# A change to a kernel

A Trainium2 kernel in Tile. Each change is traced through the code before it is run; then its result is given, and at the end why.

## The inputs

From the reference program:

~~~python
D_MODEL = 1024
BATCH = 1
SEQ = 256
DEPTH = 2
GRID_W = 64
CTX_LEN = 256
ATT_HEADS = 8
ATT_HEAD_DIM = 64
ATT_QK_DIM = ATT_HEADS * 2 * ATT_HEAD_DIM
ATT_V_DIM = ATT_HEADS * 2 * ATT_HEAD_DIM
Q_BLOCK = 128
ROPE_BASE = 10000.0
ROPE_PAIRS = ATT_HEAD_DIM // 4
SSD_D_INNER = 2 * D_MODEL
SSD_HEAD_DIM = 64
SSD_HEADS = SSD_D_INNER // SSD_HEAD_DIM
SSD_GROUPS = 8
SSD_STATE = 128
SSD_CONV = 5
SSD_CHUNK = 128
SSD_CONV_DIM = SSD_D_INNER + 2 * SSD_GROUPS * SSD_STATE
D_FF = 4 * D_MODEL
N_BRANCH = 2
N_MOD = 6
IN_DIM = 2 * ATT_QK_DIM + ATT_V_DIM + SSD_D_INNER + SSD_CONV_DIM + 2 * SSD_HEADS + N_BRANCH * D_MODEL
kernel_name = 'hybrid_diffattn_ssd_dit_trunk'
~~~

The reference program's inputs, by name, type and shape:

~~~text
x: float32 [1, 256, 1024]
c: float32 [1, 1024]
ctx: float32 [1, 256, 1024]
c_ctx: float32 [1024]
ada_w: float32 [2, 1024, 6144]
ada_b: float32 [2, 6144]
norm_mix_g: float32 [2, 1024]
w_in: float32 [2, 1024, 11328]
conv_w: float32 [2, 5, 4096]
conv_b: float32 [2, 4096]
dt_bias_f: float32 [2, 32]
dt_bias_b: float32 [2, 32]
a_log_f: float32 [2, 32]
a_log_b: float32 [2, 32]
ssd_d: float32 [2, 32]
ssd_norm_g: float32 [2, 2048]
lambda_q1: float32 [2, 64]
lambda_k1: float32 [2, 64]
lambda_q2: float32 [2, 64]
lambda_k2: float32 [2, 64]
attn_subln_g: float32 [2, 128]
w_attn_o: float32 [2, 1024, 1024]
w_ssd_o: float32 [2, 2048, 1024]
w_out: float32 [2, 1024, 1024]
norm_mlp_g: float32 [2, 1024]
w_mlp1: float32 [2, 1024, 4096]
w_mlp2: float32 [2, 4096, 1024]
final_norm_g: float32 [1024]
~~~

## The kernel

This version passes the check below. Parts that the changes do not touch are left out, as marked.

~~~python
import math
from contextlib import ExitStack
import numpy as np
import concourse.bass as bass
import concourse.tile as tile
from concourse import mybir
from concourse._compat import with_exitstack
F32 = mybir.dt.float32
F32R = mybir.dt.float32r
BF16 = mybir.dt.bfloat16
I32 = mybir.dt.int32
AF = mybir.ActivationFunctionType
ALU = mybir.AluOpType
AX = mybir.AxisListType
PSUM = bass.MemoryType.PSUM
DRAM = bass.MemoryType.DRAM
P = 128
D = 1024
KD = D // P
SEQ = 256
TOK = 512
NT = 4
DEPTH = 2
G = 8
HPG = 4
HD = 64
KF = 4
NV = 8 + 8 + 16 + 160 + 32 + 16 + 1 + 48
VB = 272
@with_exitstack
def trunk(ctx, tc, x_in, c_in, ada_w, wt, wb, pv, rows, consts, fin_g, out):
    nc = tc.nc
    V, A, PE, GP = nc.vector, nc.scalar, nc.tensor, nc.gpsimd
    pool = lambda name, bufs=1, **kw: ctx.enter_context(tc.tile_pool(name=name, bufs=bufs, **kw))
# ... lines 35 to 39 left out
    pp = pool("pp", bufs=3, space=PSUM)
    pm = pool("pm", bufs=5, space=PSUM)
    onecol = cp.tile([P, 1], F32, name="onecol")
    V.memset(onecol, 1.0)
    cact_d = dp.tile([P, 2, D], F32, name="cact_d")
    modcs = []
    for l in range(DEPTH):
        modcs.append(cp.tile([P, 48, 2], F32, name=f"modc{l}"))
    def S_tile(i, n=TOK):
        return sp.tile([P, n], F32, tag=f"S{i}", name=f"S{i}")
    def raw_tile(src, n):
        raw = wp.tile([P, n], F32, tag="raw", name="raw", bufs=4)
        nc.sync.dma_start(raw, src)
        return raw
    def load_w(src, n=D, eng=None):
        raw = raw_tile(src, n)
        hi = wp.tile([P, n], F32R, tag="whi", name="whi", bufs=3)
        A.copy(hi, raw)
        lo = wp.tile([P, n], F32R, tag="wlo", name="wlo", bufs=2)
        (eng or GP).tensor_sub(lo, raw, hi.bitcast(F32))
        return hi, lo
    def mm3(ps, w, xs, cols, first=True, last=True):
        hi, lo = w
        c = slice(*cols)
        nk = len(xs)
        for k, (xh, xl) in enumerate(xs):
            ks = slice(k * P, (k + 1) * P)
            PE.matmul(ps[:, c], lhsT=hi[:, ks], rhs=xh[:, c], start=first and k == 0, stop=False)
            PE.matmul(ps[:, c], lhsT=hi[:, ks], rhs=xl[:, c], start=False, stop=False)
            PE.matmul(ps[:, c], lhsT=lo[:, ks], rhs=xh[:, c], start=False, stop=last and k == nk - 1)
    def rsqrt_small(pl, y, x, shp):
        t = pl.tile(shp, F32, tag="nwt", name="nwt", bufs=2)
        V.tensor_scalar(t.bitcast(I32), x.bitcast(I32), 1, None, op0=ALU.logical_shift_right)
        V.tensor_scalar(y.bitcast(I32), t.bitcast(I32), -1.0, float(0x5F3759DF), op0=ALU.mult, op1=ALU.add)
        V.tensor_scalar(x, x, -0.5, None, op0=ALU.mult)
        for _ in range(3):
            V.tensor_mul(t, y, y)
            V.tensor_mul(t, t, x)
            V.scalar_tensor_tensor(out=y, in0=t, scalar=1.5, in1=y, op0=ALU.add, op1=ALU.mult)
    def rstd_bc(pl, parts, T, scale, eps, table=False):
        nt = T // P
        pss = []
        for t in range(nt):
            pss.append(pm.tile([P, 1], F32, tag="m", name="ps_ss"))
        for i, a in enumerate(parts):
            for t in range(nt):
                PE.matmul(pss[t], lhsT=a[:, t * P:(t + 1) * P], rhs=onecol, start=i == 0, stop=i == len(parts) - 1)
        m = pl.tile([P, nt], F32, tag="nm", name="nm", bufs=2)
        y = pl.tile([P, nt], F32, tag="ny", name="ny", bufs=2)
        for t in range(nt):
            V.tensor_scalar(m[:, t:t + 1], pss[t], scale, eps, op0=ALU.mult, op1=ALU.add)
        if table:
            A.activation(m, m, AF.Sqrt)
            V.reciprocal(y, m)
        else:
            rsqrt_small(pl, y, m, [P, nt])
        pb = pm.tile([P, T], F32, tag="m", name="ps_bc")
        for t in range(nt):
            PE.matmul(pb[:, t * P:(t + 1) * P], lhsT=y[:, t:t + 1].to_broadcast([P, P]), rhs=ident,
                      start=True, stop=True)
        return pb
    def sumsq(pl, accs, src, T, f):
        if f == 0:
            A.activation(accs, src, AF.Square)
            return [accs]
        sq = pl.tile([P, T], F32, tag="sq", name="sq", bufs=2)
        A.activation(sq, src, AF.Square)
        if f == KD - 1:
            return [accs, sq]
        V.tensor_add(accs, accs, sq)
        return [accs]
    def ada(pl, ca, l, tiles, streams, split=(), load=None):
        for f in tiles:
            raw = (load or raw_tile)(ada_w[l, f], D)
            for s in streams:
                junk = pl.tile([P, D], BF16, tag="junk", name="junk", bufs=2)
                if f in split:
                    pr = pl.tile([P, D], F32, tag="prod", name="prod", bufs=2)
                    GP.tensor_mul(pr, raw, ca[:, s, :])
                    A.activation(junk, pr, AF.Copy, scale=0.5, accum_out=modcs[l][:, f, s:s + 1])
                else:
                    V.tensor_tensor_reduce(out=junk, in0=raw, in1=ca[:, s, :], scale=0.5, scalar=0.0,
                                           op0=ALU.mult, op1=ALU.add, accum_out=modcs[l][:, f, s:s + 1])
    def ada_bias(l, f0, f1, ns):
        V.tensor_tensor(modcs[l][:, f0:f1, 0:ns], modcs[l][:, f0:f1, 0:ns],
                        pvs[l][:, 241 + f0:241 + f1].unsqueeze(2).to_broadcast([P, f1 - f0, ns]), op=ALU.add)
    def h_tiles():
        hs = []
        for k in range(KD):
            hi = hp.tile([P, TOK], F32R, tag=f"hh{k}", name=f"hh{k}")
            lo = hp.tile([P, TOK], F32R, tag=f"hl{k}", name=f"hl{k}")
            hs.append((hi, lo))
        return hs
    def make_h(pl, hs, xs, rb, aff, bof, s):
        a, b = s * SEQ, s * SEQ + SEQ
        for k in range(KD):
            t = pl.tile([P, SEQ], F32, tag="ht", name="ht", bufs=4)
            V.tensor_mul(t, xs[k][:, a:b], rb)
            V.tensor_scalar(t, t, aff[:, k, s:s + 1], bof[:, k, s:s + 1], op0=ALU.mult, op1=ALU.add)
            hi, lo = hs[k]
            A.copy(hi[:, a:b], t)
            GP.tensor_sub(lo[:, a:b], t, hi[:, a:b].bitcast(F32))
    npool = ctx.enter_context(tc.tile_pool(name="np", bufs=1))
    cst = cp.tile([P, 8 * P + 544], F32, name="cst")
    ident, Um, Lm, SLm, SUm, ones = (cst[:, i * P:(i + 1) * P] for i in range(6))
    Uc, Lc = cst[:, 6 * P + 544:7 * P + 544], cst[:, 7 * P + 544:8 * P + 544]
    cos = cst[:, 6 * P:6 * P + 256]
    sin = cst[:, 6 * P + 256:6 * P + 512]
    ind = cst[:, 6 * P + 512:6 * P + 544]
    pvs = []
    for l in range(DEPTH):
        pvs.append(cp.tile([P, NV], F32, name=f"pv{l}"))
    fing = cp.tile([P, KD], F32, name="fing")
    def load_consts():
        nc.sync.dma_start(cst, consts)
        for l in range(DEPTH):
            nc.sync.dma_start(pvs[l], pv[l])
        nc.sync.dma_start(fing, fin_g)
    parts = []
    with tc.tile_pool(name="t0", bufs=1) as t0:
        cact = t0.tile([P, 2, D], F32, name="cact")
        nc.sync.dma_start(cact, c_in)
        for s in range(2):
            ct = t0.tile([P, D], F32, tag="ct", name="ct", bufs=2)
            A.activation(ct, cact[:, s, :], AF.Tanh, scale=0.5)
            V.scalar_tensor_tensor(out=cact[:, s, :], in0=ct, scalar=1.0, in1=cact[:, s, :], op0=ALU.add, op1=ALU.mult)
        def early_raw(src, n):
            raw = t0.tile([P, n], F32, tag="eraw", name="eraw", bufs=11)
            nc.sync.dma_start(raw, src)
            return raw
        xs = []
        for f in range(16):
            ada(t0, cact, 0, (f,), (0, 1), split=(0, 2, 5, 7, 10, 12), load=early_raw)
            if 3 <= f < 11:
                k = f - 3
                t = S_tile(k)
                nc.sync.dma_start(t, x_in[:, k, :])
                xs.append(t)
                sq = t0.tile([P, TOK], F32, tag="sq", name="sq", bufs=8)
                A.activation(sq, t, AF.Square)
                parts.append(sq)
            if f == 12:
                load_consts()
                rb = rstd_bc(t0, parts, TOK, 1.0 / D, 1e-6)
                rbs2 = [rb[:, 0:SEQ], rb[:, SEQ:TOK]]
        nc.sync.dma_start(cact_d, cact)
    x_spill = [x_in[:, k, :] for k in range(KD)]
    for l in range(DEPTH):
        full = l < DEPTH - 1
        T = TOK if full else SEQ
        ntq = T // P
        chunks = (2, 3, 0, 1) if full else (0, 1)
        lam_init = 0.8 - 0.6 * math.exp(-0.3 * l)
        widx = [0]
        cnt = [0]
        def alt(n=2):
            cnt[0] += 1
            return V if not full and cnt[0] % n == 0 else GP
        def next_w(eng=None):
            i = widx[0]
            widx[0] += 1
            return load_w(wt[l, i], eng=eng)
        lay = ExitStack()
        lp = lay.enter_context(tc.tile_pool(name=f"lp{l}", bufs=1))
        pvl = pvs[l]
        nmg, nlg, sng = pvl[:, 0:8], pvl[:, 8:16], pvl[:, 16:32]
        cw, cb, dch, subg = pvl[:, 32:192], pvl[:, 192:224], pvl[:, 224:240], pvl[:, 240:241]
        modc = modcs[l]
        if l == 0:
            ada_bias(l, 0, 16, 2)
        aff1 = lp.tile([P, KD, 2], F32, name="aff1")
        V.scalar_tensor_tensor(out=aff1, in0=modc[:, 8:16, :], scalar=1.0,
                               in1=nmg.unsqueeze(2).to_broadcast([P, KD, 2]), op0=ALU.add, op1=ALU.mult)
        with tc.tile_pool(name=f"t1{l}", bufs=1) as t1:
            hs = h_tiles()
            for s in range(2):
                make_h(t1, hs, xs, rbs2[s], aff1, modc[:, 0:8, :], s)
        if l > 0:
            x_spill = []
            for k in range(KD):
                d = dp.tile([P, T], F32, tag=f"xd{k}", name=f"xd{k}")
                nc.sync.dma_start(d, xs[k][:, :T])
                x_spill.append(d)
        ph = ExitStack()
        wk = ph.enter_context(tc.tile_pool(name=f"wk{l}", bufs=1))
        def tmp(tag="th", bufs=2, n=TOK):
            return wk.tile([P, n], F32, tag=tag, name=tag, bufs=bufs)
        rowt = tmp("es", 4)[:, 0:384]
        nc.sync.dma_start(rowt, rows[l])
        lamp = tmp("es", 4)[:, 0:128].rearrange("p (a c) -> p a c", a=2)
        rl = rowt[:, 128:384].rearrange("p (a b c) -> p a b c", a=2, b=2)
        V.tensor_mul(lamp, rl[:, :, 0, :], rl[:, :, 1, :])
        lams = wk.tile([P, 2], F32, name="lams")
        V.tensor_reduce(lams, lamp, axis=AX.X, op=ALU.add)
        A.activation(lams, lams, AF.Exp)
        neglam = wk.tile([P, 1], F32, name="neglam")
        V.scalar_tensor_tensor(out=neglam, in0=lams[:, 1:2], scalar=-lam_init, in1=lams[:, 0:1],
                               op0=ALU.add, op1=ALU.subtract)
        subs = wk.tile([P, 1], F32, name="subs")
        V.tensor_scalar(subs, subg, 1.0 - lam_init, None, op0=ALU.mult)
        u = tmp("yz", 2)[:, :NT * 64].rearrange("p (t h) -> p t h", t=NT)
        vt = [[None, None] for _ in range(NT)]
        KP = ((0, 3), (3, 6), (6, 8))
        order = [(j, (0, 1, 2, 3)) for j in range(4)]
        if l:
            order = [(0, (0, 1)), (1, (0, 1)), (0, (2, 3)), (1, (2, 3))] + order[2:]
        for j, toks_ in order:
            psv = {}
            for t in toks_:
                if t % 2 == 0:
                    ps = pp.tile([P, TOK], F32, tag="pp", name="ps_v")
                else:
                    ps = pm.tile([P, TOK], F32, tag="m", name="ps_v2")
                psv[t] = ps
            for a, b in KP:
                o = j * KD * VB + a * VB
                hi, lo = load_w(wb[l, :, o:o + (b - a) * VB], n=(b - a) * VB, eng=alt())
                for t in toks_:
                    for k in range(a, b):
                        xh, xl = hs[k]
                        r = slice((k - a) * VB, (k - a + 1) * VB)
                        ts_ = slice(t * P, (t + 1) * P)
                        ps = psv[t]
                        PE.matmul(ps[:, :VB], lhsT=xh[:, ts_], rhs=hi[:, r], start=k == 0, stop=False)
                        PE.matmul(ps[:, :VB], lhsT=xl[:, ts_], rhs=hi[:, r], start=False, stop=False)
                        PE.matmul(ps[:, :VB], lhsT=xh[:, ts_], rhs=lo[:, r], start=False, stop=k == KD - 1)
            for t in toks_:
                ps = psv[t]
                if j == 0:
# ... lines 269 to 271 left out
                for half in range(2):
                    if vt[t][half] is None:
                        vt[t][half] = S_tile(2 * t + half)
                    a, b = max(lo_c, half * 512), min(hi_c, half * 512 + 512)
                    if a < b:
                        A.copy(vt[t][half][:, a - half * 512:b - half * 512], ps[:, a - c0:b - c0])
        def t256(tag, bufs):
            return tmp(tag, bufs)[:, :NT * 64].rearrange("p (t h) -> p t h", t=NT)
        dt = t256("aT", 2)
        e = t256("th", 2)
        s2 = t256("yz", 2)
        V.scalar_tensor_tensor(out=e, in0=u, scalar=-1.0, in1=u, op0=ALU.mult, op1=ALU.max)
        A.activation(e, e, AF.Exp, scale=-1.0)
        V.tensor_scalar(s2, e, 2.0, None, op0=ALU.add)
        V.reciprocal(s2, s2)
        V.tensor_mul(e, e, s2)
        V.tensor_mul(s2, e, e)
        V.tensor_scalar(dt, s2, 1.0 / 17.0, 1.0 / 15.0, op0=ALU.mult, op1=ALU.add)
        for q in (13, 11, 9, 7, 5, 3, 1):
            V.tensor_mul(dt, dt, s2)
            V.tensor_scalar(dt, dt, 1.0 / q, None, op0=ALU.add)
        V.tensor_scalar(u, u, 0.0, None, op0=ALU.max)
        V.tensor_scalar(e, e, 2.0, None, op0=ALU.mult)
        V.tensor_mul(dt, dt, e)
        V.tensor_add(dt, dt, u)
        ea = wk.tile([P, 64], F32, name="ea")
        A.activation(ea, rowt[:, 64:128], AF.Exp)
        V.tensor_scalar(ea, ea, -1.0, None, op0=ALU.mult)
        dta = t256("aT", 2)
        V.tensor_mul(dta, dt, ea.unsqueeze(1).to_broadcast([P, NT, 64]))
        ecs = wk.tile([P, NT, 64], F32, name="ecs")
        wst = wk.tile([P, NT, 64], F32, name="wst")
        cdec = wk.tile([P, NT, 64], F32, name="cdec")
        for dst, mf, mb in ((ecs, Um, Lm), (wst, SLm, SUm), (cdec, ones, ones)):
            ps = pm.tile([P, NT, 64], F32, tag="m", name="ps_cs")
# ... lines 307 to 310 left out
        for d in range(2):
            ps = pm.tile([P, NT, P], F32, tag="m", name="ps_ct")
# ... lines 313 to 317 left out
            csr = wk.tile([P, NT, P], F32R, name=f"csr{d}")
# ... lines 319 to 321 left out
            lt = wk.tile([P, NT, P], F32R, name=f"lt{d}")
# ... lines 323 to 331 left out
        V.tensor_scalar(ecs, ecs, 0.5, None, op0=ALU.mult)
        dt4 = wk.tile([P, NT, 64], F32, name="dt4")
        V.tensor_scalar(dt4, dt, 0.25, None, op0=ALU.mult)
        dch5 = wk.tile([P, 16], F32, name="dch5")
        V.tensor_scalar(dch5, dch, 0.5, None, op0=ALU.mult)
        sng5 = lp.tile([P, 16], F32, name="sng5")
        V.tensor_scalar(sng5, sng, 0.5, None, op0=ALU.mult)
        ssacc = npool.tile([P, TOK], F32, tag="acc", name="ssacc")[:, :T]
        yz_d, att_d = [], []
        def proj(n, eng=None, name="ps_p"):
            w = next_w(eng)
            ps = pp.tile([P, TOK], F32, tag="pp", name=name)
            mm3(ps, w, hs, (0, n))
            return ps
        def conv_silu(ps, wi, n, tag, bufs):
            ns = n // SEQ
            a = wk.tile([P, TOK], F32, tag=tag, name=tag, bufs=bufs)
# ... lines 349 to 361 left out
        def mixer(g, x2, b2, c2, qts):
            half, hc = g // 4, (g % 4) * P
            s0a = wk.tile([P, 4], F32, tag="s0a", name="s0a", bufs=2)
            ssa = wk.tile([P, 4], F32, tag="ssa", name="ssa", bufs=2)
            osb = wk.tile([P, 4, P], F32, tag="osb", name="osb", bufs=1)
# ... lines 367 to 369 left out
            def span(t):
                return (0, TOK) if t < 2 else (SEQ, SEQ)
            def scores(t):
                koff, nk = span(t)
                es = []
                mx = wk.tile([P, 4], F32, tag="mx", name="mx", bufs=4)
                for c in range(2):
                    ps = pm.tile([P, TOK], F32, tag="m", name="ps_sc")
# ... lines 378 to 394 left out
            def atr(t):
                koff, nk = span(t)
                pt = pm.tile([P, TOK], F32, tag="m", name="ps_at")
                for kt in range(nk // P):
                    PE.transpose(pt[:, kt * P:(kt + 1) * P], ets[t][:, kt * P:(kt + 1) * P], ident)
                aT = tmp("aT", 2)
                A.copy(aT[:, :nk], pt[:, :nk])
                ats[t] = aT
            def pvm(t):
                koff, nk = span(t)
                po = pm.tile([P, P], F32, tag="m", name="ps_o")
                for kt in range(nk // P):
                    PE.matmul(po, lhsT=ats[t][:, kt * P:(kt + 1) * P], rhs=vt[kt + koff // P][half][:, hc:hc + P],
                              start=kt == 0, stop=kt == nk // P - 1)
                A.activation(osb[:, t, :], po, AF.Square, accum_out=ssa[:, t:t + 1])
                A.copy(osb[:, t, :], po)
            def onorm():
                n = slice(0, ntq)
                y = wk.tile([P, 4], F32, tag="ya", name="ya", bufs=2)
                V.scalar_tensor_tensor(out=s0a[:, n], in0=s0a[:, n], scalar=1e-6, in1=s0a[:, n], op0=ALU.mult, op1=ALU.mult)
                V.scalar_tensor_tensor(out=s0a[:, n], in0=ssa[:, n], scalar=1.0 / P, in1=s0a[:, n], op0=ALU.mult, op1=ALU.add)
                rsqrt_small(wk, y[:, n], s0a[:, n], [P, ntq])
                for t in tq:
                    A.activation(osb[:, t, :], osb[:, t, :], AF.Copy, scale=y[:, t:t + 1])
            def oT():
                pt = pm.tile([P, TOK], F32, tag="m", name="ps_oT")
                for t in tq:
                    PE.transpose(pt[:, t * P:(t + 1) * P], osb[:, t, :], ident)
                if g % 2 == 0:
                    att_d.append(dp.tile([P, 2, T], F32, tag=f"att{g // 2}", name=f"att{g // 2}"))
                ao = tmp("yz", 2)
                A.activation(ao[:, :T], pt[:, :T], AF.Copy, scale=subs)
                nc.sync.dma_start(att_d[g // 2][:, g % 2, :], ao[:, :T])
            xtok = wk.tile([P, NT, 2 * P], F32, tag="xtok", name="xtok")
            btok = wk.tile([P, NT, P], F32, tag="btok", name="btok")
            hf = slice(4 * g, 4 * g + 4)
            hb = slice(32 + 4 * g, 36 + 4 * g)
            Hs, xds, cbs, Es, Ms, Rs = {}, {}, {}, {}, {}, {}
            ysb = wk.tile([P, ntq, HPG, HD], F32, tag="ysb", name="ysb")
            y1 = wk.tile([P, 2, T], F32, tag="y1", name="y1")
            def toks():
                for i in range(2):
                    pt = pm.tile([P, NT, P], F32, tag="m", name="ps_xt")
                    for t in range(NT):
                        PE.transpose(pt[:, t, :], x2[i][:, t * P:(t + 1) * P], ident)
                    A.mul(xtok[:, :, i * P:(i + 1) * P], pt, 0.5)
                pt = pm.tile([P, NT, P], F32, tag="m", name="ps_bt")
                for t in range(NT):
                    PE.transpose(pt[:, t, :], b2[:, t * P:(t + 1) * P], ident)
                A.mul(btok, pt, 0.5)
            def xdec(t, d):
                xd = wk.tile([P, HPG, HD], F32, tag="xd", name="xd", bufs=2)
                V.tensor_tensor(xd, xtok[:, t, :].rearrange("p (h e) -> p h e", h=HPG),
                                wst[:, t, hf if d == 0 else hb].unsqueeze(2).to_broadcast([P, HPG, HD]), op=ALU.mult)
                xds[t, d] = xd
            def state(t, d, nxt):
                ps = pm.tile([P, HPG, HD], F32, tag="m", name="ps_st")
                PE.matmul(ps, lhsT=btok[:, t, :], rhs=xds[t, d], start=True, stop=True)
                hh = hf if d == 0 else hb
                if nxt not in Hs:
                    Hs[nxt] = wk.tile([P, 2, HPG, HD] if nxt < 2 else [P, HPG, HD], F32, tag=f"H{nxt}", name=f"H{nxt}")
                H = Hv(nxt, d)
                if t == (2, 3)[d]:
                    A.copy(H, ps)
                else:
                    V.tensor_tensor(H, Hv(t, d), cdec[:, t, hh].unsqueeze(2).to_broadcast([P, HPG, HD]), op=ALU.mult)
                    V.tensor_add(H, H, ps)
            def Hv(t, d):
                return Hs[t][:, d] if t < 2 else Hs[t]
            def rbuild(t):
                for d in range(2):
                    R = wk.tile([P, HPG, P], F32R, tag="R", name="R", bufs=4)
                    for h in range(HPG):
                        GP.tensor_scalar(R[:, h, :], csrs[d][:, t, :].bitcast(F32), ind[:, 4 * g + h:4 * g + h + 1], 1.0,
                                         op0=ALU.mult, op1=ALU.mult)
                    Rs.setdefault(t, []).append(R)
            def cbm(t):
                tk = slice(t * P, (t + 1) * P)
                pcb = pm.tile([P, P], F32, tag="m", name="ps_cb")
                PE.matmul(pcb, lhsT=b2[:, tk], rhs=c2[:, tk], start=True, stop=True)
                cbu = wk.tile([P, P], F32, tag="cbu", name="cbu", bufs=2)
                V.tensor_mul(cbu, pcb, Um)
                cbl = wk.tile([P, P], F32, tag="cbl", name="cbl", bufs=2)
                V.tensor_mul(cbl, pcb, Lm)
                M = wk.tile([P, HPG, P], F32, tag="M", name="M", bufs=2)
# ... lines 480 to 484 left out
            def seg(t):
                E = wk.tile([P, HPG, P], F32, tag="E", name="E", bufs=1)
                pss = []
                for d in range(2):
                    pse = pm.tile([P, HPG, P], F32, tag="m", name="ps_sg")
                    PE.matmul(pse, lhsT=lts[d][:, t, :], rhs=Rs[t][d], start=True, stop=True)
                    pss.append(pse)
                A.copy(E, pss[0])
                V.tensor_tensor(E, E, pss[1], op=ALU.min)
                A.activation(E, E, AF.Exp)
                V.tensor_mul(Ms[t], Ms[t], E)
            def ych(t):
                tk = slice(t * P, (t + 1) * P)
                M = Ms[t]
                py = pm.tile([P, 2, P], F32, tag="m", name="ps_y")
                for h in range(HPG):
                    o = (h % 2) * HD
                    PE.matmul(py[o:o + HD, h // 2, :], lhsT=xtok[:, t, h * HD:(h + 1) * HD], rhs=M[:, h, :],
                              start=True, stop=True)
                dirs = [d for d in range(2) if not ((t == 2 and d == 0) or (t == 3 and d == 1))]
                pz = pm.tile([P, 2, HPG, HD], F32, tag="m", name="ps_z")
                d0, d1 = dirs[0], dirs[-1] + 1
                PE.matmul(pz[:, d0:d1], lhsT=c2[:, tk], rhs=Hs[t] if t >= 2 else Hs[t][:, d0:d1], start=True, stop=True)
                for i in range(2):
                    V.scalar_tensor_tensor(out=y1[:, i, tk], in0=x2[i][:, tk], scalar=dch5[:, 2 * g + i:2 * g + i + 1],
                                           in1=py[:, i, :], op0=ALU.mult, op1=ALU.add)
                for h in range(HPG):
                    for d in dirs:
                        w = ecs[:, t, d * 32 + 4 * g + h:d * 32 + 4 * g + h + 1]
                        if d == dirs[0]:
                            A.activation(ysb[:, t, h, :], pz[:, d, h, :], AF.Copy, scale=w)
                        else:
                            V.scalar_tensor_tensor(out=ysb[:, t, h, :], in0=pz[:, d, h, :], scalar=w,
                                                   in1=ysb[:, t, h, :], op0=ALU.mult, op1=ALU.add)
            def yout():
                yd = dp.tile([P, 2, T], F32, tag=f"yz{g}", name=f"yz{g}")
                for i in range(2):
                    pt = pm.tile([P, TOK], F32, tag="m", name="ps_yT")
                    for t in tq:
                        PE.transpose(pt[:, t * P:(t + 1) * P], ysb[:, t, 2 * i:2 * i + 2, :], ident)
                    yz = tmp("yz", 2)
                    V.tensor_add(yz[:, :T], y1[:, i, :], pt[:, :T])
                    V.tensor_mul(yz[:, :T], yz[:, :T], z2s[g][i][:, :T])
                    nc.sync.dma_start(yd[:, i, :], yz[:, :T])
                    if g == 0 and i == 0:
                        A.activation(ssacc, yz[:, :T], AF.Square)
                    else:
                        sq = tmp()
                        A.activation(sq[:, :T], yz[:, :T], AF.Square)
                        V.tensor_add(ssacc, ssacc, sq[:, :T])
                yz_d.append(yd)
            if full:
                toks(); xdec(2, 0); xdec(3, 1); rbuild(2); yield
                cbm(2); state(2, 0, 3); state(3, 1, 2); scores(0); xdec(3, 0); xdec(2, 1); yield
# ... lines 539 to 546 left out
                yout()
            else:
                toks(); xdec(2, 0); xdec(3, 1); rbuild(0); yield
                scores(0); state(2, 0, 3); state(3, 1, 2); xdec(3, 0); xdec(2, 1); yield
# ... lines 551 to 559 left out
        def step():
            for gen in list(live):
                if next(gen, 0) == 0:
                    live.remove(gen)
        def rope(raw, qk):
# ... lines 565 to 570 left out
            q0 = wk.tile([P, 2, TOK], F32R, tag="q0", name="q0")
            q1 = wk.tile([P, 2, TOK], F32R, tag="q1", name="q1")
            kl = wk.tile([P, TOK], F32R, tag="kl", name="kl")
# ... lines 574 to 581 left out
        z2s = {}
        def zproj(g):
            z2s[g] = []
            for i in range(2):
                step()
                ps = proj(T)
                t = tmp()
                A.activation(t[:, :T], ps[:, :T], AF.Tanh, scale=0.5)
                z = wk.tile([P, T], F32, tag=f"z2{i}", name=f"z2{i}")
                V.scalar_tensor_tensor(out=z, in0=t[:, :T], scalar=1.0, in1=ps[:, :T], op0=ALU.add, op1=ALU.mult)
                z2s[g].append(z)
        for g in range(G):
# ... lines 594 to 602 left out
            qk = wk.tile([P, 2, TOK], F32, tag="qk", name="qk", bufs=1)
# ... lines 604 to 626 left out
        hpool = late.enter_context(tc.tile_pool(name=f"hpool{l}", bufs=1))
        todo = []
        if full:
            lt_pool = late.enter_context(tc.tile_pool(name="late", bufs=1))
            cact = lt_pool.tile([P, 2, D], F32, name="cact2")
# ... lines 632 to 634 left out
        def more_ada(n=1):
            for _ in range(min(n, len(todo))):
                al, f, st = todo.pop(0)
                ada(lt_pool, cact, al, (f,), st)
        gp = ExitStack()
        gpool = gp.enter_context(tc.tile_pool(name=f"gp{l}", bufs=2))
        yp = gp.enter_context(tc.tile_pool(name=f"yp{l}", bufs=1))
        def pair_split(r, dst, scale):
            for i in range(2):
                rv = r[:, i * T:(i + 1) * T]
                if scale is not None:
                    V.tensor_scalar(rv, rv, scale[:, i:i + 1], None, op0=ALU.mult)
                hi, lo = dst(i)
                A.copy(hi, rv)
                (V if i == 0 else GP).tensor_sub(lo, rv, hi.bitcast(F32))
                yield hi, lo
        def big(tag, k):
            hi = yp.tile([P, T], F32R, tag=f"{tag}h{k}", name=f"{tag}h{k}")
            lo = yp.tile([P, T], F32R, tag=f"{tag}l{k}", name=f"{tag}l{k}")
            return hi, lo
        tgs, att, yzs = [], [], []
        for f in range(KD):
            ps = proj(T, alt())
            t = yp.tile([P, T], F32, name=f"gs{f}")
            A.activation(t, ps[:, :T], AF.Tanh, scale=0.5)
            tgs.append(t)
            more_ada()
        for j in range(4):
            r = raw_tile(att_d[j].rearrange("p a t -> p (a t)"), 2 * T)
            att += pair_split(r, lambda i: big('A', 2 * j + i), None)
        def yz_load(j):
            r = raw_tile(yz_d[j].rearrange("p a t -> p (a t)"), 2 * T)
            return pair_split(r, lambda i: big("B" if j < 4 else "A", (2 * j + i) % 8), sng5[:, 2 * j:2 * j + 2])
        for f in range(KD):
            w = next_w(alt())
            pa = pp.tile([P, TOK], F32, tag="pp", name="ps_ao")
            mm3(pa, w, att, (0, T))
            V.scalar_tensor_tensor(out=m1[f], in0=m1[f], scalar=1.0, in1=pa[:, :T], op0=ALU.add, op1=ALU.mult)
            if f % 2:
                yzs += yz_load(f // 2)
            more_ada()
        rbs = rstd_bc(lp, [ssacc], T, 0.25 / 2048.0, 1e-6)
        for f in range(KD):
            V.scalar_tensor_tensor(out=tgs[f], in0=tgs[f], scalar=1.0, in1=rbs, op0=ALU.add, op1=ALU.mult)
        mg = []
        for q in range(2):
            for f in range(KD):
                pa = pp.tile([P, TOK], F32, tag="pp", name="ps_so")
                mm3(pa, next_w(alt()), yzs[8 * q:8 * q + 8], (0, T))
                t = gpool.tile([P, T], F32, tag="gt", name="gt")
                V.tensor_mul(t, tgs[f], pa[:, :T])
                more_ada()
                if q == 0:
                    GP.tensor_add(m1[f], m1[f], t)
                    if f < 4:
                        yzs += yz_load(4 + f)
                else:
                    V.tensor_add(t, t, m1[f])
                    hi, lo = big("B", f)
                    A.copy(hi, t)
                    V.tensor_sub(lo, t, hi.bitcast(F32))
                    mg.append((hi, lo))
        if full:
            ada_bias(0, 16, 48, 2)
        segs = [(0, 0, SEQ)] + ([(1, SEQ, TOK)] if full else [])
        ns = len(segs)
        mod2h = lp.tile([P, KD, ns], F32, name="mod2h")
        V.tensor_scalar(mod2h, modc[:, 16:24, 0:ns], 0.5, None, op0=ALU.mult)
        aff2 = lp.tile([P, KD, ns], F32, name="aff2")
        V.scalar_tensor_tensor(out=aff2, in0=modc[:, 32:40, 0:ns], scalar=1.0,
                               in1=nlg.unsqueeze(2).to_broadcast([P, KD, ns]), op0=ALU.add, op1=ALU.mult)
        warm = lp.tile([P, 1], F32, name="warm")
        ml = ExitStack()
        xs = []
        for f in range(KD):
            xt = S_tile(f, T)
            nc.sync.dma_start(xt, x_spill[f])
            xs.append(xt)
        hs = h_tiles()
        w0 = widx[0]
        def resid(pl, s, gate, xs_in, tag, ss, f0=0):
            a, b = s * SEQ, s * SEQ + SEQ
            acc = pl.tile([P, SEQ], F32, tag=f"ac{s}", name=f"ac{s}")
            parts = None
            for f in range(KD):
                w = next_w(alt() if not full else (V if f % 2 else GP))
                ps = pp.tile([P, TOK], F32, tag="pp", name=tag)
                mm3(ps, w, xs_in, (a, b))
                V.scalar_tensor_tensor(out=xs[f][:, a:b], in0=ps[:, a:b], scalar=gate[:, f, s:s + 1], in1=xs[f][:, a:b],
                                       op0=ALU.mult, op1=ALU.add)
                parts = sumsq(pl, acc, xs[f][:, a:b], SEQ, f)
                if ss and f == 2:
                    A.activation(warm, acc[:, 0:1], AF.Sqrt)
            return rstd_bc(hpool, parts, SEQ, 1.0 / D, 1e-6, table=True)
        for s in range(ns):
            widx[0] = w0
            rb = resid(hpool, s, mod2h, mg, "ps_out", s == 0)
            make_h(hpool, hs, xs, rb, aff2, modc[:, 24:32, :], s)
        gp.close()
        mp = ml.enter_context(tc.tile_pool(name=f"mp{l}", bufs=1))
        for q in range(KF):
            rs = []
            pss = {}
            nsplit = 3 if q == 0 and full else 0
            w0 = widx[0]
            for j in range(nsplit):
                pss[j] = pp.tile([P, TOK], F32, tag="pp", name="ps_h")
                mm3(pss[j], next_w(V if j % 2 else GP), hs, (0, SEQ))
            widx[0] = w0
            for j in range(8):
                if j < nsplit:
                    ps = pss[j]
                    mm3(ps, next_w(V if j % 2 else GP), hs, (SEQ, TOK))
                else:
                    ps = proj(T, alt(3))
                r = mp.tile([P, T], F32, tag="r", name="r", bufs=3)
                V.tensor_scalar(r, ps[:, :T], 0.0, None, op0=ALU.max)
                V.tensor_mul(r, r, ps[:, :T])
                hi = mp.tile([P, TOK], F32R, tag=f"rh{j}", name=f"rh{j}", bufs=2)
                lo = mp.tile([P, TOK], F32R, tag=f"rl{j}", name=f"rl{j}", bufs=2)
                A.copy(hi[:, :T], r)
                V.tensor_sub(lo[:, :T], r, hi[:, :T].bitcast(F32))
                rs.append((hi, lo))
                if j < 6:
                    more_ada()
            if q < KF - 1:
                for f in range(KD):
                    w = next_w(alt(3))
                    ps = pp.tile([P, TOK], F32, tag="pp", name="ps_m2")
                    mm3(ps, w, rs, (0, T))
                    for s, a, b in segs:
                        V.scalar_tensor_tensor(out=xs[f][:, a:b], in0=ps[:, a:b], scalar=modc[:, 40 + f, s:s + 1],
                                               in1=xs[f][:, a:b], op0=ALU.mult, op1=ALU.add)
                    more_ada()
            else:
                if full:
                    ada_bias(1, 0, 16, 2)
                    ada_bias(1, 16, 48, 1)
                w0 = widx[0]
                rbs2 = []
                for s in range(ns):
                    widx[0] = w0
                    rbs2.append(resid(hpool, s, modc[:, 40:48, :], rs, "ps_m2", False))
        ml.close()
        late.close()
        if not full:
            for f in range(KD):
                V.tensor_mul(xs[f], xs[f], rbs2[0])
                A.activation(xs[f], xs[f], AF.Copy, scale=fing[:, f:f + 1])
                nc.sync.dma_start(out[:, f, :], xs[f])
        lay.close()
def _tiles(w):
    kt, n = w.shape[0] // P, w.shape[1] // P
    return w.reshape(kt, P, n, P).transpose(2, 1, 0, 3)
def _layout(inp):
    f = lambda a: np.ascontiguousarray(np.asarray(a))
    inp = {k: np.asarray(v) for k, v in inp.items()}
    cols = lambda a: a.reshape(-1, P).T
    arr = {}
    xc = np.concatenate([inp["x"][0], inp["ctx"][0]], 0)
    arr["x_in"] = f(xc.T.reshape(KD, P, TOK).transpose(1, 0, 2))
    arr["c_in"] = f(np.broadcast_to(np.stack([inp["c"][0], inp["c_ctx"]]), (P, 2, D)))
    arr["ada_w"] = f(inp["ada_w"].transpose(0, 2, 1).reshape(DEPTH, 48, P, D))
    wts, wbs, pvs, rws = [], [], [], []
    for l in range(DEPTH):
        wi = inp["w_in"][l]
        sec = lambda o, n: _tiles(wi[:, o:o + n])
        q, k, z = sec(0, 1024), sec(1024, 1024), sec(3072, 2048)
        x, b, c = sec(5120, 2048), sec(7168, 1024), sec(8192, 1024)
        ga, gs = sec(9280, 1024), sec(10304, 1024)
        ao = _tiles(inp["w_attn_o"][l])
        so = _tiles(inp["w_ssd_o"][l]).reshape(8, P, 2, 8, P).transpose(0, 2, 1, 3, 4)
        wo = _tiles(inp["w_out"][l])
        m1 = _tiles(inp["w_mlp1"][l])
        m2 = _tiles(inp["w_mlp2"][l]).reshape(8, P, KF, 8, P).transpose(2, 0, 1, 3, 4)
        t = []
        for g in range(G):
            t += [x[2 * g], x[2 * g + 1], b[g], c[g], q[g], k[g]]
            t += [z[2 * g - 2], z[2 * g - 1]] if g else []
        t += [z[14], z[15]]
        t += list(ga) + list(gs) + list(ao)
        t += list(so[:, 0]) + list(so[:, 1])
        t += list(wo)
        for i in range(KF):
            t += list(m1[8 * i:8 * i + 8]) + list(m2[i])
        wts.append(np.stack(t).reshape(len(t), P, D))
        dv = np.concatenate([wi[:, 9216:9280], wi[:, 2048:3072]], 1)
        wbs.append(dv.reshape(KD, P, 4, VB).transpose(1, 2, 0, 3).reshape(P, 4 * KD * VB))
# ... lines 823 to 827 left out
        rw = np.concatenate([inp["dt_bias_f"][l], inp["dt_bias_b"][l], inp["a_log_f"][l], inp["a_log_b"][l],
                             inp["lambda_q1"][l], inp["lambda_k1"][l], inp["lambda_q2"][l], inp["lambda_k2"][l]])
# ... lines 830 to 838 left out
    arr["consts"] = f(np.concatenate([m.astype(np.float32) for m in masks]
                                     + [np.tile(cs, (4, 1)), np.concatenate([-sn, sn, -sn, sn], 0), np.tile(np.eye(32), (4, 1))]
# ... lines 841 to 843 left out
_ORDER = ["x_in", "c_in", "ada_w", "wt", "wb", "pv", "rows", "consts", "fin_g"]
def kernel(**inputs):
    import concourse.bacc as bacc
    from concourse.bass_utils import run_bass_kernel_spmd
    arr = _layout(inputs)
    nc = bacc.Bacc("TRN2", target_bir_lowering=False, num_devices=1)
    args = [nc.dram_tensor(n, arr[n].shape, mybir.dt.from_np(arr[n].dtype), kind="ExternalInput").ap() for n in _ORDER]
    out = nc.dram_tensor("out", (P, KD, SEQ), F32, kind="ExternalOutput").ap()
    with tile.TileContext(nc) as tc:
        trunk(tc, *args, out)
    r = run_bass_kernel_spmd(nc, [arr], core_ids=[0])
    o = r.results[0]["out"]
    return np.ascontiguousarray(o.transpose(1, 0, 2).reshape(D, SEQ).T)[None]
~~~

## The check

Each version is built for the chip and then run in the instruction-level simulator with its race detector on. The run must end, and the outputs must be finite and agree with the reference within bounds. A version can fail by a data race, a semaphore race, a deadlock, NaN or inf, wrong values, a read of memory that it has not written, or a refusal by the build. The simulator fills memory that was never written with NaN and refuses most reads of bytes that still belong to an earlier tile. Tile gives a tile its slot at its first write; tiles of one tag take their slots in the order in which the code first writes them, while other ready work may be reordered; a deadlock over slots is found when the kernel is built.

## Change 1, to the kernel above

~~~diff
--- before.py
+++ after.py
@@ -130,15 +130,19 @@
             lo = hp.tile([P, TOK], F32R, tag=f"hl{k}", name=f"hl{k}")
             hs.append((hi, lo))
         return hs
-    def make_h(pl, hs, xs, rb, aff, bof, s):
+    def make_h(pl, hs, xs, rb, aff, bof, s, k):
         a, b = s * SEQ, s * SEQ + SEQ
-        for k in range(KD):
-            t = pl.tile([P, SEQ], F32, tag="ht", name="ht", bufs=4)
-            V.tensor_mul(t, xs[k][:, a:b], rb)
-            V.tensor_scalar(t, t, aff[:, k, s:s + 1], bof[:, k, s:s + 1], op0=ALU.mult, op1=ALU.add)
-            hi, lo = hs[k]
-            A.copy(hi[:, a:b], t)
-            GP.tensor_sub(lo[:, a:b], t, hi[:, a:b].bitcast(F32))
+        t = pl.tile([P, SEQ], F32, tag="ht", name="ht", bufs=3)
+        V.tensor_mul(t, xs[k][:, a:b], rb)
+        V.tensor_scalar(t, t, aff[:, k, s:s + 1], bof[:, k, s:s + 1], op0=ALU.mult, op1=ALU.add)
+        hi, lo = hs[k]
+        A.copy(hi[:, a:b], t)
+        GP.tensor_sub(lo[:, a:b], t, hi[:, a:b].bitcast(F32))
+    def affine(l, f0, g0, ns):
+        a = npool.tile([P, KD, 2], F32, tag=f"aff{f0}{l}", name=f"aff{f0}{l}")
+        V.scalar_tensor_tensor(out=a[:, :, 0:ns], in0=modcs[l][:, f0:f0 + 8, 0:ns], scalar=1.0,
+                               in1=pvs[l][:, g0:g0 + 8].unsqueeze(2).to_broadcast([P, KD, ns]), op0=ALU.add, op1=ALU.mult)
+        return a
     npool = ctx.enter_context(tc.tile_pool(name="np", bufs=1))
     cst = cp.tile([P, 8 * P + 544], F32, name="cst")
     ident, Um, Lm, SLm, SUm, ones = (cst[:, i * P:(i + 1) * P] for i in range(6))
@@ -151,18 +155,25 @@
         pvs.append(cp.tile([P, NV], F32, name=f"pv{l}"))
     fing = cp.tile([P, KD], F32, name="fing")
     def load_consts():
-        nc.sync.dma_start(cst, consts)
+        nc.sync.dma_start(cst[:, P:], consts[:, P:])
         for l in range(DEPTH):
             nc.sync.dma_start(pvs[l], pv[l])
         nc.sync.dma_start(fing, fin_g)
     parts = []
     with tc.tile_pool(name="t0", bufs=1) as t0:
         cact = t0.tile([P, 2, D], F32, name="cact")
-        nc.sync.dma_start(cact, c_in)
+        orow = t0.tile([1, P], F32, name="orow")
+        V.memset(orow, 1.0)
         for s in range(2):
-            ct = t0.tile([P, D], F32, tag="ct", name="ct", bufs=2)
-            A.activation(ct, cact[:, s, :], AF.Tanh, scale=0.5)
-            V.scalar_tensor_tensor(out=cact[:, s, :], in0=ct, scalar=1.0, in1=cact[:, s, :], op0=ALU.add, op1=ALU.mult)
+            cr = t0.tile([1, D], F32, name=f"cr{s}")
+            nc.sync.dma_start(cr, c_in[s:s + 1, :])
+            for h in range(2):
+                hs_ = slice(h * 512, h * 512 + 512)
+                pc = pp.tile([P, 512], F32, tag="pp", name="ps_c")
+                PE.matmul(pc, lhsT=orow, rhs=cr[:, hs_], start=True, stop=True)
+                ct = t0.tile([P, 512], F32, tag="ct", name="ct", bufs=2)
+                A.activation(ct, pc, AF.Tanh, scale=0.5)
+                V.scalar_tensor_tensor(out=cact[:, s, hs_], in0=ct, scalar=1.0, in1=pc, op0=ALU.add, op1=ALU.mult)
         def early_raw(src, n):
             raw = t0.tile([P, n], F32, tag="eraw", name="eraw", bufs=11)
             nc.sync.dma_start(raw, src)
@@ -179,10 +190,14 @@
                 A.activation(sq, t, AF.Square)
                 parts.append(sq)
             if f == 12:
-                load_consts()
+                nc.sync.dma_start(ident, consts[:, 0:P])
                 rb = rstd_bc(t0, parts, TOK, 1.0 / D, 1e-6)
                 rbs2 = [rb[:, 0:SEQ], rb[:, SEQ:TOK]]
+        load_consts()
         nc.sync.dma_start(cact_d, cact)
+        ada_bias(0, 0, 16, 2)
+        aff1 = affine(0, 8, 0, 2)
+    t1 = ctx.enter_context(tc.tile_pool(name="t1", bufs=1))
     x_spill = [x_in[:, k, :] for k in range(KD)]
     for l in range(DEPTH):
         full = l < DEPTH - 1
@@ -206,15 +221,14 @@
         cw, cb, dch, subg = pvl[:, 32:192], pvl[:, 192:224], pvl[:, 224:240], pvl[:, 240:241]
         modc = modcs[l]
         if l == 0:
-            ada_bias(l, 0, 16, 2)
-        aff1 = lp.tile([P, KD, 2], F32, name="aff1")
-        V.scalar_tensor_tensor(out=aff1, in0=modc[:, 8:16, :], scalar=1.0,
-                               in1=nmg.unsqueeze(2).to_broadcast([P, KD, 2]), op0=ALU.add, op1=ALU.mult)
-        with tc.tile_pool(name=f"t1{l}", bufs=1) as t1:
             hs = h_tiles()
-            for s in range(2):
-                make_h(t1, hs, xs, rbs2[s], aff1, modc[:, 0:8, :], s)
-        if l > 0:
+        def h_ctx():
+            for k in range(KD):
+                make_h(t1, hs, xs, rbs2[1], aff1, modc[:, 0:8, :], 1, k)
+        if l == 0:
+            for k in range(KD):
+                make_h(t1, hs, xs, rbs2[0], aff1, modc[:, 0:8, :], 0, k)
+        else:
             x_spill = []
             for k in range(KD):
                 d = dp.tile([P, T], F32, tag=f"xd{k}", name=f"xd{k}")
@@ -237,13 +251,14 @@
                                op0=ALU.add, op1=ALU.subtract)
         subs = wk.tile([P, 1], F32, name="subs")
         V.tensor_scalar(subs, subg, 1.0 - lam_init, None, op0=ALU.mult)
-        u = tmp("yz", 2)[:, :NT * 64].rearrange("p (t h) -> p t h", t=NT)
+        u = tmp("rw", 1)[:, :NT * 64].rearrange("p (t h) -> p t h", t=NT)
         vt = [[None, None] for _ in range(NT)]
         KP = ((0, 3), (3, 6), (6, 8))
         order = [(j, (0, 1, 2, 3)) for j in range(4)]
-        if l:
-            order = [(0, (0, 1)), (1, (0, 1)), (0, (2, 3)), (1, (2, 3))] + order[2:]
-        for j, toks_ in order:
+        order = [(0, (0, 1)), (1, (0, 1)), (0, (2, 3)), (1, (2, 3))] + order[2:]
+        for i, (j, toks_) in enumerate(order):
+            if i == 1:
+                h_ctx()
             psv = {}
             for t in toks_:
                 if t % 2 == 0:
@@ -279,7 +294,7 @@
             return tmp(tag, bufs)[:, :NT * 64].rearrange("p (t h) -> p t h", t=NT)
         dt = t256("aT", 2)
         e = t256("th", 2)
-        s2 = t256("yz", 2)
+        s2 = t256("yz", 1)
         V.scalar_tensor_tensor(out=e, in0=u, scalar=-1.0, in1=u, op0=ALU.mult, op1=ALU.max)
         A.activation(e, e, AF.Exp, scale=-1.0)
         V.tensor_scalar(s2, e, 2.0, None, op0=ALU.add)
@@ -422,7 +437,7 @@
                     PE.transpose(pt[:, t * P:(t + 1) * P], osb[:, t, :], ident)
                 if g % 2 == 0:
                     att_d.append(dp.tile([P, 2, T], F32, tag=f"att{g // 2}", name=f"att{g // 2}"))
-                ao = tmp("yz", 2)
+                ao = tmp("yz", 1)
                 A.activation(ao[:, :T], pt[:, :T], AF.Copy, scale=subs)
                 nc.sync.dma_start(att_d[g // 2][:, g % 2, :], ao[:, :T])
             xtok = wk.tile([P, NT, 2 * P], F32, tag="xtok", name="xtok")
@@ -522,15 +537,15 @@
                     pt = pm.tile([P, TOK], F32, tag="m", name="ps_yT")
                     for t in tq:
                         PE.transpose(pt[:, t * P:(t + 1) * P], ysb[:, t, 2 * i:2 * i + 2, :], ident)
-                    yz = tmp("yz", 2)
-                    V.tensor_add(yz[:, :T], y1[:, i, :], pt[:, :T])
-                    V.tensor_mul(yz[:, :T], yz[:, :T], z2s[g][i][:, :T])
-                    nc.sync.dma_start(yd[:, i, :], yz[:, :T])
+                    yz = y1[:, i, :]
+                    V.tensor_add(yz, yz, pt[:, :T])
+                    V.tensor_mul(yz, yz, z2s[g][i])
+                    nc.sync.dma_start(yd[:, i, :], yz)
                     if g == 0 and i == 0:
-                        A.activation(ssacc, yz[:, :T], AF.Square)
+                        A.activation(ssacc, yz, AF.Square)
                     else:
                         sq = tmp()
-                        A.activation(sq[:, :T], yz[:, :T], AF.Square)
+                        A.activation(sq[:, :T], yz, AF.Square)
                         V.tensor_add(ssacc, ssacc, sq[:, :T])
                 yz_d.append(yd)
             if full:
@@ -673,7 +688,8 @@
             if f % 2:
                 yzs += yz_load(f // 2)
             more_ada()
-        rbs = rstd_bc(lp, [ssacc], T, 0.25 / 2048.0, 1e-6)
+            if f == 4:
+                rbs = rstd_bc(lp, [ssacc], T, 0.25 / 2048.0, 1e-6)
         for f in range(KD):
             V.scalar_tensor_tensor(out=tgs[f], in0=tgs[f], scalar=1.0, in1=rbs, op0=ALU.add, op1=ALU.mult)
         mg = []
@@ -700,9 +716,7 @@
         ns = len(segs)
         mod2h = lp.tile([P, KD, ns], F32, name="mod2h")
         V.tensor_scalar(mod2h, modc[:, 16:24, 0:ns], 0.5, None, op0=ALU.mult)
-        aff2 = lp.tile([P, KD, ns], F32, name="aff2")
-        V.scalar_tensor_tensor(out=aff2, in0=modc[:, 32:40, 0:ns], scalar=1.0,
-                               in1=nlg.unsqueeze(2).to_broadcast([P, KD, ns]), op0=ALU.add, op1=ALU.mult)
+        aff2 = affine(l, 32, 8, ns)
         warm = lp.tile([P, 1], F32, name="warm")
         ml = ExitStack()
         xs = []
@@ -712,7 +726,7 @@
             xs.append(xt)
         hs = h_tiles()
         w0 = widx[0]
-        def resid(pl, s, gate, xs_in, tag, ss, f0=0):
+        def resid(pl, s, gate, xs_in, tag, ss, after=None):
             a, b = s * SEQ, s * SEQ + SEQ
             acc = pl.tile([P, SEQ], F32, tag=f"ac{s}", name=f"ac{s}")
             parts = None
@@ -725,11 +739,17 @@
                 parts = sumsq(pl, acc, xs[f][:, a:b], SEQ, f)
                 if ss and f == 2:
                     A.activation(warm, acc[:, 0:1], AF.Sqrt)
+                if after:
+                    after(f)
             return rstd_bc(hpool, parts, SEQ, 1.0 / D, 1e-6, table=True)
+        rb2 = []
         for s in range(ns):
             widx[0] = w0
-            rb = resid(hpool, s, mod2h, mg, "ps_out", s == 0)
-            make_h(hpool, hs, xs, rb, aff2, modc[:, 24:32, :], s)
+            rb2.append(resid(hpool, s, mod2h, mg, "ps_out", s == 0,
+                             (lambda k: make_h(t1, hs, xs, rb2[0], aff2, modc[:, 24:32, :], 0, k)) if s else None))
+        if not full:
+            for k in range(KD):
+                make_h(t1, hs, xs, rb2[0], aff2, modc[:, 24:32, :], 0, k)
         gp.close()
         mp = ml.enter_context(tc.tile_pool(name=f"mp{l}", bufs=1))
         for q in range(KF):
@@ -740,6 +760,8 @@
             for j in range(nsplit):
                 pss[j] = pp.tile([P, TOK], F32, tag="pp", name="ps_h")
                 mm3(pss[j], next_w(V if j % 2 else GP), hs, (0, SEQ))
+                for k in ((), (0, 1, 2, 3), (4, 5, 6, 7))[j]:
+                    make_h(t1, hs, xs, rb2[1], aff2, modc[:, 24:32, :], 1, k)
             widx[0] = w0
             for j in range(8):
                 if j < nsplit:
@@ -770,11 +792,14 @@
                 if full:
                     ada_bias(1, 0, 16, 2)
                     ada_bias(1, 16, 48, 1)
+                    aff1 = affine(1, 8, 0, 2)
+                    hs = h_tiles()
                 w0 = widx[0]
                 rbs2 = []
                 for s in range(ns):
                     widx[0] = w0
-                    rbs2.append(resid(hpool, s, modc[:, 40:48, :], rs, "ps_m2", False))
+                    rbs2.append(resid(hpool, s, modc[:, 40:48, :], rs, "ps_m2", False,
+                                      (lambda k: make_h(t1, hs, xs, rbs2[0], aff1, modcs[1][:, 0:8, :], 0, k)) if s else None))
         ml.close()
         late.close()
         if not full:
@@ -793,7 +818,7 @@
     arr = {}
     xc = np.concatenate([inp["x"][0], inp["ctx"][0]], 0)
     arr["x_in"] = f(xc.T.reshape(KD, P, TOK).transpose(1, 0, 2))
-    arr["c_in"] = f(np.broadcast_to(np.stack([inp["c"][0], inp["c_ctx"]]), (P, 2, D)))
+    arr["c_in"] = f(np.stack([inp["c"][0], inp["c_ctx"]]))
     arr["ada_w"] = f(inp["ada_w"].transpose(0, 2, 1).reshape(DEPTH, 48, P, D))
     wts, wbs, pvs, rws = [], [], [], []
     for l in range(DEPTH):
~~~

### Trace

1. The hunks in order.
 - `make_h` handles one k per call; tag `ht` goes from 4 to 3 bufs. New `affine` puts `aff{f0}{l}` in `npool`.
 - `load_consts` loads `cst[:, P:]`. `c_in` becomes [2, D] and is broadcast by a K=1 matmul into `pp`; `ct` shrinks to [P, 512].
 - At f == 12 only `ident` is loaded, and `load_consts()` follows the loop. `ada_bias(0,0,16,2)` and `aff1` are formed inside t0.
 - `t1` becomes a permanent pool. The layer head drops its own `aff1`; `h_ctx` is called in the v loop at i == 1; `order` is the same for both layers.
 - `u` moves to tag `rw`, bufs 1. Tag `yz` has bufs 1; `yout` works in place in `y1`.
 - `rbs` is computed at f == 4. `aff2` comes from `affine`. `resid` gains `after`, and `make_h` calls are interleaved in resid and the MLP.
 - Layer-1 `hs` is allocated at the end of layer 0. `_layout` gives the small `c_in`.

2. `PE.matmul(pc, lhsT=orow, rhs=cr[:, hs_], start=True, stop=True)`: K=1, M=128, N=512 fp32, one bank. `orow` is memset and `cr` is loaded by DMA. Result pc[p, n] = 1.0 * c[n]. `ct` = tanh(c/2) and cact = (ct+1)*pc, with one PSUM tensor input, which is legal. s = 0, 1 with h = 0, 1 cover both 1024-wide rows. Four `pp` allocations on 3 slots: the fourth waits for the first's two readers, both of which precede it. `cr0` and `cr1` have distinct names. `c_in[s:s+1, :]` is [1, 1024], matching `cr`, and `_layout` stacks two rows of 1024. Whether fp32 matmul rounds the value matters only slightly.

3. Are constants used before loading? `rstd_bc` at f == 12 uses `onecol`, `ident` and `parts`. `ident` is loaded one line earlier from columns 0:128, and the rest after the loop. `ada` at f = 13..15 reads no `pvs`. `ada_bias(0, 0, 16, 2)` reads `pvs[0]` after `load_consts`. `affine(0, 8, 0, 2)` reads `pvs[0][:, 0:8]`, the old `nmg`, and modc 8:16. Both match the old code. The two `cst` writes are disjoint.

4. Does PSUM `rb` survive? `rbs2` holds a pm tile of tag `m`, 5 slots. In layer 0, k = 0..7 of s = 0 are read at the head, and s = 1 in `h_ctx` at i == 1. Pass i == 0 handles toks (0, 1): one `pp` and one `m`. So two `m` slots are used, and the reads precede any wrap. For `rb` from f == 12 `rstd_bc` takes 4 `m` for pss and a fifth for pb, so `ps_v2` takes a freed one.

5. Is `hs` written before the reads at i == 0? For toks (0, 1), lhsT is `xh[:, 0:256]`, which s = 0 wrote. At i == 1, `h_ctx()` writes 256:512 for toks 2, 3, first read at i = 2. Order entries (0,(0,1)), (1,(0,1)), (0,(2,3)), (1,(2,3)) cover every pair for j = 0 and 1, and `order[2:]` covers j = 2 and 3. For j = 0, the omitted lines write `u` for t; layer 1 already used this order, so they handle partial toks. The `vt` allocation is the remaining concern.

6. `vt[t][half] = S_tile(2 * t + half)` reuses tags S0..S7, which hold `xs`. In layer 0 at i = 0, t = 0 first writes S0 and S1, t = 1 S2 and S3. Tag S has one slot here as far as the printed lines show (the sp pool line is left out). `xs[0]` is read by `h_ctx` for s = 1 through `xs[k][:, SEQ:TOK]`, at i == 1, after the i == 0 copies. The copy is conditional on a < b. With j = 0 the columns are 0..271, 64 of them dt, so the v range is 0..208: half 0 has a < b and `A.copy(vt[0][0]...)` is traced before `h_ctx`. So S0 (t = 0, half 0) and S2 (t = 1, half 0) get new tiles whose first writes come before `make_h` reads `xs[0]` and `xs[2]` columns 256:512. S1 and S3 are allocated, but are first written at i = 1, after `h_ctx`.

7. Does something save this? In layer 0 x is spilled only as `x_in`, and `make_h` uses `xs`, not the spill. The question is whether `sp` has two bufs. Lines 35 to 39 are left out. The printed lines do not settle the count, so one slot is assumed. Tile binds the slot at first write, so `A.copy(vt[0][0]...)` waits for `xs[0]` to be released; data cannot be overwritten early.

8. Is that wait a cycle? `xs[0]` is released by `V.tensor_mul(t, xs[0][:, 256:512], rb)`. It needs `xs[0]`, `rb` and an `ht` slot. None depends on `vt` or on the evacuation of `ps_v`. An `ht` slot is freed by `A.copy(hi...)` and `GP.tensor_sub(lo...)`, which need only t and `hs`. `h_ctx` takes no `pp`, `m`, `raw` or `whi` slot. It is ready work that can pass the blocked ScalarE copy, then the copy issues. With one slot this is a delay and not a cycle; with two there is no wait. In layer 1 the extra reader is the spill DMA, also free of `vt`.

9. Layer 0's second norm. During resid s = 1, `after(f)` calls `make_h` for s = 0 with `rb2[0]`, already appended; `xs[k][:, 0:256]` is final by then. The list `rb2[1]` is read in the MLP at j = 1 (k 0..3) and j = 2 (k 4..7). The first three `mm3` calls read columns 0:256 only. Columns 256:512 are first read in the following loop, after all eight k. `rb2` holds at most two `m` tiles plus two `ps_ss`, 4 of 5 slots.

10. Layer 0's end. `ada_bias(1, ...)` precedes `affine(1, 8, 0, 2)`. `hs = h_tiles()` comes after the last `proj` of q = 3, so old readers are all traced and the new writes wait for them. `after` in s = 1 writes columns 0:256 from `rbs2[0]`. `rbs2[1]` lives until layer 1's `h_ctx`; between them only `ps_v2` takes an `m` slot. Layer 1 skips `h_tiles()`, so `hs` is the filled set, and `aff1` is the `aff81` tile. With ns = 1, `after` is None and layer 1's second norm is done by the explicit loop, before the MLP; nsplit is 0 there.

11. `affine(l, 32, 8, ns)` reads modc 32:40 and pv 8:16, the old `nlg`. Only `[:, :, 0:ns]` is written, and only s < ns is read. The names aff80, aff320, aff81 and aff321 differ.

12. `yout` in place: `y1` is [P, 2, T], so `yz` is [P, T], equal to `z2s[g][i]`. `V.tensor_add(yz, yz, pt[:, :T])` has one PSUM input and exact overlap. The next group's `y1` waits for the DMA and the Square, neither of which needs the next group. `ao` on one `yz` slot waits only for an earlier DMA, or, for the first `ao` of a layer, for the last read of `s2`. `s2` at `yz` is now alone, as `u` moved to `rw`. The other users of `rw`, if any, are in omitted lines (rope); `u` is last read in `V.tensor_add(dt, dt, u)`, before any mixer or rope.

13. `rbs` at f == 4: `ssacc` is complete only if every generator ended. `step()` is not called by `proj` or anything after the left-out lines to 626, and the earlier place was also past that. `rbs` holds one `m` slot until the `tgs` loop; the loop f = 5..7 uses `pp` only.

14. Space: t0 gains 8 KiB for `cr`, 0.5 KiB for `orow`, and loses 4 KiB of `ct`: +4.5 KiB. `t1` holds 3 KiB throughout; `wk` loses 2 KiB of `yz` and gains 2 KiB only if `rw` is new; `hpool` loses 4 KiB. t0 sums to roughly 93 KiB, beside about 36 for `wp`, 32 for `hp`, 16 for `sp` and 12 for constants: about 189 of 208. The `wk` phase grows by 1 to 3 KiB, and its total cannot be formed from printed lines.

15. No certain fault remains. The riskiest new access is `h_ctx` reading `xs[k][:, 256:512]` after `vt` tiles on tags S0 and S2 are first written; it closes by the slot wait and by `V.tensor_mul(t, xs[k][:, a:b], rb)` needing nothing from `vt`. Residual risk is the `wk` space and that slot wait being judged a deadlock. The forecast is a pass.

Verdict before the run: it passes the check (chance of passing: 80 in 100).

### Result

The version passed the check.

## Why change 1 passed

A near version read memory that it had not written, or went out of bounds:

~~~text
RuntimeError: Attempt to read data for sbuf tensor cst_83 (id: 9) accessed memory that's uninitialized
~~~

From that version to this one:

~~~diff
--- before.py
+++ after.py
@@ -156,5 +156,5 @@
     fing = cp.tile([P, KD], F32, name="fing")
     def load_consts():
-        nc.sync.dma_start(cst, consts)
+        nc.sync.dma_start(cst[:, P:], consts[:, P:])
         for l in range(DEPTH):
             nc.sync.dma_start(pvs[l], pv[l])
@@ -191,4 +191,5 @@
                 parts.append(sq)
             if f == 12:
+                nc.sync.dma_start(ident, consts[:, 0:P])
                 rb = rstd_bc(t0, parts, TOK, 1.0 / D, 1e-6)
                 rbs2 = [rb[:, 0:SEQ], rb[:, SEQ:TOK]]
~~~

The easiest place to break is the use of `ident` inside `rstd_bc` at `f == 12`. `PE.matmul(pb[...], lhsT=y[:, t:t + 1].to_broadcast([P, P]), rhs=ident, ...)` reads columns 0 to 127 of `cst`, while the change moves `load_consts()` behind the loop. The line `nc.sync.dma_start(ident, consts[:, 0:P])`, written just before the `rstd_bc` call, puts those bytes there first, and Tile makes the matmul wait for that DMA. The deferred load then fills only `cst[:, P:]`, so the two writes are disjoint. Nothing in the remaining loop trips reads another part of `cst` or any `pvs`; `ada_bias` and `affine` come after the load.

The near version had neither the early `ident` load nor the split. Its whole-`cst` load was written after `rstd_bc`, so the matmul preceded in program order the only writer of its operand. The message names `cst_83` as read while uninitialized. It does not name the reader, but in the printed code this matmul is the only reader of `cst` written before the load. Tile orders accesses as the code writes them and does not bring a later write forward to serve an earlier read. The deciding rule, that a read needs an earlier write of its bytes, comes from the check and the message; the order comes from the code. A chip run of either version is not run.

The trace in hindsight. The forecast was right. Step 3 decided it: it found the `ident` load one line before its first reader, though step 15 ranked a different access as the riskiest. Step 6 is false in "S1 and S3 are allocated, but are first written at i = 1". With 64 dt columns first and `VB = 272`, entry j = 1 covers v columns 208 to 479, all below 512. Half 1 is first written at j = 2, index 4 of `order`. For the same reason its earlier sentence, that at i = 0 "t = 0 first writes S0 and S1, t = 1 S2 and S3", is false: only S0 and S2 are written there. The step's finding on S0 and S2 is unaffected. Steps 7, 12 and 14 rested on left-out lines: the slot count of `sp`, other users of `rw`, and the `wk` total. The pass settles that the version fits and that the slot wait of step 8, if there is one, is no deadlock, but not the slot count.

To carry over. When a constant load is moved later to free the DMA queues, list every reader of each slice of that tile between the old and new place, including those inside helpers such as `rstd_bc`, and check that each slice read there still has an earlier write.
